# Scalar-engine sum of squares for the input RMS norm during the first projection

A Trainium2 kernel in raw Bass, reviewed for correctness before it was run.

## The reference

~~~python
import jax, jax.numpy as jnp
from jax import lax
import numpy as np
D_MODEL = 2048
BATCH = 1
SEQ = 256
DEPTH = 1
CHUNK = 64
H_A = 8
DK_A = 128
DV_A = 128
D_A = H_A * DK_A
H_B = 8
DH_B = 128
D_B = H_B * DH_B
N_PAST_CHUNKS = 8
BAND = N_PAST_CHUNKS + 1
REL_FUTURE = CHUNK - 1
REL_PAST = 2 * CHUNK - 1
N_REL = REL_FUTURE + REL_PAST + 1
D_FF = -(-8 * D_MODEL // (3 * 256)) * 256
N_IN = 4 * D_A + 3 * D_B + 2 * D_MODEL
EPS = 1e-6
def rms_norm(x, gain):
    xf = x.astype(jnp.float32)
    y = xf * lax.rsqrt(jnp.mean(xf * xf, axis=-1, keepdims=True) + EPS)
    return (y * gain.astype(jnp.float32)).astype(x.dtype)
def hgrn_lower_bounds(lb_logits):
    p = jax.nn.softmax(lb_logits.astype(jnp.float32), axis=0)
    return jnp.cumsum(p, axis=0)[:DEPTH]
def hgrn2_mixer(q, f_logit, i, g, lb, out_gain):
    B, T, _ = q.shape
    n_chunks = T // CHUNK
    f32 = jnp.float32
    lbf = lb.astype(f32)
    f = lbf + (1.0 - lbf) * jax.nn.sigmoid(f_logit.astype(f32))
    log_f = jnp.log(f)
    k = 1.0 - f
    qs = jax.nn.silu(q.astype(f32))
    def to_chunks(t, dh):
        return t.reshape(B, n_chunks, CHUNK, H_A, dh).transpose(1, 0, 3, 2, 4)
    qc, kc, lfc = to_chunks(qs, DK_A), to_chunks(k, DK_A), to_chunks(log_f, DK_A)
    vc = to_chunks(i.astype(f32), DV_A)
    causal = jnp.tril(jnp.ones((CHUNK, CHUNK), dtype=bool))[:, :, None]
    def step(S, inp):
        qj, kj, lfj, vj = inp
        b = jnp.cumsum(lfj, axis=2)
        o_inter = jnp.einsum('bhtk,bhkv->bhtv', qj * jnp.exp(b), S)
        rel = jnp.where(causal, b[:, :, :, None, :] - b[:, :, None, :, :], -jnp.inf)
        decay = jnp.exp(rel)
        scores = jnp.einsum('bhtk,bhsk,bhtsk->bhts', qj, kj, decay)
        o_intra = jnp.einsum('bhts,bhsv->bhtv', scores, vj)
        b_last = b[:, :, -1:, :]
        S_new = jnp.exp(b_last[:, :, 0, :, None]) * S + jnp.einsum(
            'bhsk,bhsv->bhkv', kj * jnp.exp(b_last - b), vj)
        return S_new, o_inter + o_intra
    S0 = jnp.zeros((B, H_A, DK_A, DV_A), f32)
    _, o = lax.scan(step, S0, (qc, kc, lfc, vc))
    o = o.transpose(1, 0, 3, 2, 4).reshape(B, T, H_A, DV_A)
    o = o * lax.rsqrt(jnp.mean(o * o, axis=-1, keepdims=True) + EPS)
    o = o.reshape(B, T, D_A) * out_gain.astype(f32)
    o = o * jax.nn.silu(g.astype(f32))
    return o.astype(q.dtype)
def head_rms_norm(t, gain):
    tf = t.astype(jnp.float32)
    y = tf * lax.rsqrt(jnp.mean(tf * tf, axis=-1, keepdims=True) + EPS)
    return y * gain.astype(jnp.float32)
def chunked_relpos_attention(q, k, v, q_gain, k_gain, rel_bias):
    B, T, _ = q.shape
    n_chunks = T // CHUNK
    def heads(t):
        return t.reshape(B, n_chunks, CHUNK, H_B, DH_B).transpose(0, 3, 1, 2, 4)
    qh = head_rms_norm(heads(q), q_gain)
    kh = head_rms_norm(heads(k), k_gain)
    vh = heads(v).astype(jnp.float32)
    pad = ((0, 0), (0, 0), (N_PAST_CHUNKS, 0), (0, 0), (0, 0))
    band_idx = jnp.arange(n_chunks)[:, None] + jnp.arange(BAND)[None, :]
    k_band = jnp.pad(kh, pad)[:, :, band_idx].reshape(B, H_B, n_chunks, BAND * CHUNK, DH_B)
    v_band = jnp.pad(vh, pad)[:, :, band_idx].reshape(B, H_B, n_chunks, BAND * CHUNK, DH_B)
    q_pos = jnp.arange(n_chunks)[:, None] * CHUNK + jnp.arange(CHUNK)[None, :]
    k_chunk = band_idx - N_PAST_CHUNKS
    k_pos = (k_chunk[:, :, None] * CHUNK + jnp.arange(CHUNK)[None, None, :]).reshape(
        n_chunks, BAND * CHUNK)
    valid = k_pos >= 0
    dist = q_pos[:, :, None] - k_pos[:, None, :]
    rel_idx = jnp.clip(dist, -REL_FUTURE, REL_PAST) + REL_FUTURE
    bias = rel_bias.astype(jnp.float32)[:, rel_idx]
    scale = DH_B ** -0.5
    scores = jnp.einsum('bhnqd,bhnkd->bhnqk', qh, k_band) * scale + bias[None]
    scores = jnp.where(valid[None, None, :, None, :], scores, -jnp.inf)
    p = jax.nn.softmax(scores, axis=-1)
    o = jnp.einsum('bhnqk,bhnkd->bhnqd', p, v_band)
    return o.transpose(0, 2, 3, 1, 4).reshape(B, T, D_B).astype(q.dtype)
def first_inputs(seed: int = 0) -> dict:
    key = jax.random.key(seed)
    ks = jax.random.split(key, 16)
    f32 = jnp.float32
    def nrm(k, shape, scale):
        return jax.random.normal(k, shape, f32) * scale
    return {
        "x": nrm(ks[0], (BATCH, SEQ, D_MODEL), 1.0),
        "w_in": nrm(ks[1], (DEPTH, D_MODEL, N_IN), D_MODEL ** -0.5),
        "b_gate": nrm(ks[2], (DEPTH, 2 * D_MODEL), 0.02),
        "norm_mix": 1.0 + nrm(ks[3], (DEPTH, D_MODEL), 0.02),
        "norm_ffn": 1.0 + nrm(ks[4], (DEPTH, D_MODEL), 0.02),
        "hgrn_lb_logits": nrm(ks[5], (DEPTH + 1, D_A), 0.5),
        "hgrn_out_gain": 1.0 + nrm(ks[6], (DEPTH, D_A), 0.02),
        "q_gain": 1.0 + nrm(ks[7], (DEPTH, DH_B), 0.02),
        "k_gain": 1.0 + nrm(ks[8], (DEPTH, DH_B), 0.02),
        "rel_bias": nrm(ks[9], (DEPTH, H_B, N_REL), 0.1),
        "w_proj_a": nrm(ks[10], (DEPTH, D_A, D_MODEL), D_A ** -0.5),
        "w_proj_b": nrm(ks[11], (DEPTH, D_B, D_MODEL), D_B ** -0.5),
        "w_out": nrm(ks[12], (DEPTH, D_MODEL, D_MODEL), D_MODEL ** -0.5),
        "w_ffn_in": nrm(ks[13], (DEPTH, D_MODEL, 2 * D_FF), D_MODEL ** -0.5),
        "w_ffn_out": nrm(ks[14], (DEPTH, D_FF, D_MODEL), D_FF ** -0.5),
    }
def first_block(x, w_in, b_gate, norm_mix, norm_ffn, hgrn_lb_logits, hgrn_out_gain,
              q_gain, k_gain, rel_bias, w_proj_a, w_proj_b, w_out, w_ffn_in, w_ffn_out):
    lower_bounds = hgrn_lower_bounds(hgrn_lb_logits)
    split_pts = [D_A, 2 * D_A, 3 * D_A, 4 * D_A,
                 4 * D_A + D_B, 4 * D_A + 2 * D_B, 4 * D_A + 3 * D_B]
    for l in range(DEPTH):
        h = rms_norm(x, norm_mix[l])
        proj = jnp.einsum('btd,dn->btn', h, w_in[l])
        q_a, f_a, i_a, g_a, q_b, k_b, v_b, gate_logits = jnp.split(proj, split_pts, axis=-1)
        gates = jax.nn.sigmoid((gate_logits + b_gate[l]).astype(jnp.float32)).astype(x.dtype)
        gate_a, gate_b = jnp.split(gates, 2, axis=-1)
        y_a = hgrn2_mixer(q_a, f_a, i_a, g_a, lower_bounds[l], hgrn_out_gain[l])
        y_b = chunked_relpos_attention(q_b, k_b, v_b, q_gain[l], k_gain[l], rel_bias[l])
        merged = (gate_a * jnp.einsum('btc,cd->btd', y_a, w_proj_a[l])
                  + gate_b * jnp.einsum('btc,cd->btd', y_b, w_proj_b[l]))
        x = x + jnp.einsum('btd,de->bte', merged, w_out[l])
        h = rms_norm(x, norm_ffn[l])
        gate_up = jnp.einsum('btd,df->btf', h, w_ffn_in[l])
        ff_gate, ff_up = jnp.split(gate_up, 2, axis=-1)
        x = x + jnp.einsum('btf,fd->btd', jax.nn.silu(ff_gate) * ff_up, w_ffn_out[l])
    return x
N_MIXERS = 3
EXPAND = 2
D_INNER = EXPAND * D_MODEL
CHUNK_2 = 128
A_GROUPS = 8
A_GROUP_DIM = D_INNER // A_GROUPS
B_GROUPS = 8
B_GROUP_DIM = D_INNER // B_GROUPS
POOL_WINDOWS = (2, 4, 8, 16)
C_GROUPS = len(POOL_WINDOWS)
C_GROUP_DIM = D_INNER // C_GROUPS
def _layers_of_kind(kind):
    return len(range(kind, DEPTH, N_MIXERS))
def rmsnorm(x, g):
    xf = x.astype(jnp.float32)
    y = xf * lax.rsqrt(jnp.mean(xf * xf, axis=-1, keepdims=True) + EPS)
    return (y * g.astype(jnp.float32)).astype(x.dtype)
def gmlp_mixer(h, w_in, v_gain, w_s, b_s):
    bsz, seq, _ = h.shape
    z = h @ w_in
    u, v, gate = jnp.split(z, 3, axis=-1)
    u = jax.nn.gelu(u)
    v = rmsnorm(jax.nn.gelu(v), v_gain)
    vc = v.reshape(bsz, seq // CHUNK_2, CHUNK_2, A_GROUPS, A_GROUP_DIM)
    sv = jnp.einsum('gpq,bnqgc->bnpgc', w_s, vc) + b_s.T[None, None, :, :, None]
    y = u * sv.reshape(bsz, seq, D_INNER)
    return y, gate
def fourier_mixer(h, w_in, w_mix):
    bsz, seq, _ = h.shape
    z = h @ w_in
    xb, gate = jnp.split(z, 2, axis=-1)
    xg = xb.reshape(bsz, seq, B_GROUPS, B_GROUP_DIM).astype(jnp.float32)
    f = jnp.fft.fft2(xg, axes=(1, 3), norm="ortho").real.astype(xb.dtype)
    y = jnp.einsum('bsgc,gcd->bsgd', f, w_mix).reshape(bsz, seq, D_INNER)
    return y, gate
def pool_mixer(h, w_in, w_mix, scale):
    bsz, seq, _ = h.shape
    z = h @ w_in
    xc, gate = jnp.split(z, 2, axis=-1)
    xg = xc.reshape(bsz, seq, C_GROUPS, C_GROUP_DIM)
    t = jnp.arange(seq)
    pooled = []
    for gi, w in enumerate(POOL_WINDOWS):
        xi = xg[:, :, gi, :].astype(jnp.float32)
        csum = jnp.pad(lax.cumsum(xi, axis=1), ((0, 0), (1, 0), (0, 0)))
        lo = jnp.clip(t - w // 2, 0, seq - 1)
        hi = jnp.clip(t + w - 1 - w // 2, 0, seq - 1)
        wsum = jnp.take(csum, hi + 1, axis=1) - jnp.take(csum, lo, axis=1)
        cnt = (hi - lo + 1).astype(jnp.float32)[None, :, None]
        pooled.append(wsum / cnt - xi)
    p = jnp.stack(pooled, axis=2).astype(xc.dtype)
    y = jnp.einsum('bsgc,gcd->bsgd', p, w_mix).reshape(bsz, seq, D_INNER) * scale
    return y, gate
def second_inputs(seed: int = 0) -> dict:
    key = jax.random.key(seed)
    ks = jax.random.split(key, 20)
    na, nb, nc = _layers_of_kind(0), _layers_of_kind(1), _layers_of_kind(2)
    f32 = jnp.float32
    nrm = lambda k, shape, s: jax.random.normal(k, shape, f32) * s
    din = D_MODEL ** -0.5
    dout = D_INNER ** -0.5
    return {
        "x": jax.random.normal(ks[0], (BATCH, SEQ, D_MODEL), f32),
        "a_norm": 1.0 + nrm(ks[1], (na, D_MODEL), 0.05),
        "a_w_in": nrm(ks[2], (na, D_MODEL, 3 * D_INNER), din),
        "a_v_gain": 1.0 + nrm(ks[3], (na, D_INNER), 0.05),
        "a_w_s": nrm(ks[4], (na, A_GROUPS, CHUNK_2, CHUNK_2), 0.5 * CHUNK_2 ** -0.5),
        "a_b_s": 1.0 + nrm(ks[5], (na, A_GROUPS, CHUNK_2), 0.1),
        "a_w_out": nrm(ks[6], (na, D_INNER, D_MODEL), dout),
        "b_norm": 1.0 + nrm(ks[7], (nb, D_MODEL), 0.05),
        "b_w_in": nrm(ks[8], (nb, D_MODEL, 2 * D_INNER), din),
        "b_w_mix": nrm(ks[9], (nb, B_GROUPS, B_GROUP_DIM, B_GROUP_DIM), B_GROUP_DIM ** -0.5),
        "b_w_out": nrm(ks[10], (nb, D_INNER, D_MODEL), dout),
        "c_norm": 1.0 + nrm(ks[11], (nc, D_MODEL), 0.05),
        "c_w_in": nrm(ks[12], (nc, D_MODEL, 2 * D_INNER), din),
        "c_w_mix": nrm(ks[13], (nc, C_GROUPS, C_GROUP_DIM, C_GROUP_DIM), C_GROUP_DIM ** -0.5),
        "c_scale": 1.0 + nrm(ks[14], (nc, D_INNER), 0.1),
        "c_w_out": nrm(ks[15], (nc, D_INNER, D_MODEL), dout),
        "final_norm": 1.0 + nrm(ks[16], (D_MODEL,), 0.05),
    }
def second_block(x, a_norm, a_w_in, a_v_gain, a_w_s, a_b_s, a_w_out,
              b_norm, b_w_in, b_w_mix, b_w_out,
              c_norm, c_w_in, c_w_mix, c_scale, c_w_out, final_norm):
    for i in range(DEPTH):
        kind, j = i % N_MIXERS, i // N_MIXERS
        if kind == 0:
            h = rmsnorm(x, a_norm[j])
            y, gate = gmlp_mixer(h, a_w_in[j], a_v_gain[j], a_w_s[j], a_b_s[j])
            w_out = a_w_out[j]
        elif kind == 1:
            h = rmsnorm(x, b_norm[j])
            y, gate = fourier_mixer(h, b_w_in[j], b_w_mix[j])
            w_out = b_w_out[j]
        else:
            h = rmsnorm(x, c_norm[j])
            y, gate = pool_mixer(h, c_w_in[j], c_w_mix[j], c_scale[j])
            w_out = c_w_out[j]
        x = x + (y * jax.nn.silu(gate)) @ w_out
    return rmsnorm(x, final_norm)
def setup_inputs(seed=0):
    out = dict(first_inputs(seed))
    for name, value in second_inputs(seed + 1).items():
        if name != "x":
            out[name + "_2"] = value
    return out
def reference(
    x, w_in, b_gate, norm_mix, norm_ffn, hgrn_lb_logits, hgrn_out_gain, q_gain, k_gain,
    rel_bias, w_proj_a, w_proj_b, w_out, w_ffn_in, w_ffn_out, a_norm_2, a_w_in_2, a_v_gain_2,
    a_w_s_2, a_b_s_2, a_w_out_2, b_norm_2, b_w_in_2, b_w_mix_2, b_w_out_2, c_norm_2, c_w_in_2,
    c_w_mix_2, c_scale_2, c_w_out_2, final_norm_2,
):
    x = first_block(
        x, w_in, b_gate, norm_mix, norm_ffn, hgrn_lb_logits, hgrn_out_gain, q_gain, k_gain,
        rel_bias, w_proj_a, w_proj_b, w_out, w_ffn_in, w_ffn_out,
    )
    return second_block(
        x, a_norm_2, a_w_in_2, a_v_gain_2, a_w_s_2, a_b_s_2, a_w_out_2, b_norm_2, b_w_in_2,
        b_w_mix_2, b_w_out_2, c_norm_2, c_w_in_2, c_w_mix_2, c_scale_2, c_w_out_2, final_norm_2,
    )
_drawn_inputs = setup_inputs
def setup_inputs(seed=0):
    import zlib
    import numpy as np
    out = dict(_drawn_inputs(seed))
    spreads = {}
    factors = {'b_gate': 8.0,
     'norm_mix': 5.113,
     'norm_ffn': 15.246,
     'hgrn_lb_logits': 2.679,
     'hgrn_out_gain': 7.382,
     'q_gain': 8.0,
     'k_gain': 8.0,
     'rel_bias': 22.373,
     'a_v_gain_2': 59.624,
     'a_norm_2': 8.0,
     'a_b_s_2': 8.0}
    for name, (base, spread) in spreads.items():
        noise = np.random.default_rng([zlib.crc32(name.encode()), seed]).standard_normal(out[name].shape)
        drawn = base * np.exp(spread * noise) if base else spread * noise
        out[name] = __import__('jax').numpy.asarray(drawn.astype(out[name].dtype))
    for name, factor in factors.items():
        out[name] = (out[name] * factor).astype(out[name].dtype)
    return out
~~~

## The kernel before

This version failed with a data race:

~~~text
RaceCondition: Single-core race (core 0)
WRITE(wide_80) without proper synchronization with prior op WRITE(wide_80) which is Activation instruction #16, but this WRITE is only synchronized with Activation instructions through #14.
Prior Instruction I-2297 : ACT Activation out=[dt.float32@wide_80_set:[[2048, 128], [1, 1024]], dt.float32@small_98_set+16:[[64, 128], [1, 1]]] in=[dt.float32@x_tok_54_set:[[4096, 128], [1, 1024]], 0, 1, 0] func=ActivationFunctionType.Square 
Current Instruction I-2314 : ACT Activation out=[dt.float32@wide_80_set:[[2048, 128], [1, 1024]], dt.float32@small_98_set+17:[[64, 128], [1, 1]]] in=[dt.float32@x_tok_54_set+1024:[[4096, 128], [1, 1024]], 0, 1, 0] func=ActivationFunctionType.Square 
~~~

Parts that the change does not touch are left out, as marked.

~~~python
from contextlib import ExitStack
import concourse.bass as bass
from concourse import mybir
ALU = mybir.AluOpType
ACT = mybir.ActivationFunctionType
F32 = mybir.dt.float32
F32R = mybir.dt.float32r
AX_X = mybir.AxisListType.X
P = 128
T = 256
TB = T // P
D = 2048
DT = D // P
H = 8
DH = 128
DM = H * DH
CHUNK = 64
N_REL = 191
REL_FUTURE = CHUNK - 1
FF = 5632
FT = FF // P
E2 = 4096
ET = E2 // P
G = 8
EPS = 1e-6
NEG = -3.0e38
LN_MIN = 2.0 ** -64
NB = 512
UK = 2
RING = 4
LEVELS = 8
MASKED = 7
EXT = 384
WARM = 8
# ... lines 35 to 55 left out
def build(nc, x, w_in, b_gate, norm_mix, norm_ffn, lb_logits, out_gain, q_gain, k_gain, rel_bias,
# ... lines 57 to 59 left out
    with ctx:
# ... lines 61 to 77 left out
        a_lo = new("a_lo", [DT, T], F32R)
        x_tok = new("x_tok", [TB, D])
        gain_fin = at("gain_fin", [1, D], a_at)
        shared = top[0]
        top[0] += 88 * 1024
        KB = 1024
# ... lines 84 to 111 left out
        wide = new("wide", [LEVELS, T])
        wide4 = wide[:].rearrange("p a t -> p (a t)")
        silu_g = wide4[:, 0:TB * NB].rearrange("p (b n) -> p b n", b=TB)
        ff_tok = wide4[:, TB * NB:2 * TB * NB].rearrange("p (b n) -> p b n", b=TB)
        ws_raw = at("ws_raw", [G, P], wide_at + 4 * KB)
        scan_at = top[0]
# ... lines 118 to 149 left out
        mpos = small[:, 42:44]
        ssx2 = small[:, 16:20].rearrange("p (b c) -> p b c", b=TB)
        r_tok = small[:, 44:46]
        pick = small[:, 46:46 + 2 * H - 1]
        r_x = at("r_x", [1, T], total_at)
        gp = ctx.enter_context(nc.psum_tensor("gp", [P, 2, 2, NB], F32))
        mx = ctx.enter_context(nc.psum_tensor("mx", [P, 4, NB], F32))
        turn_a, turn_b = mx[:, 2:4].rearrange("p a n -> p (a n)"), mx[:, 2:4].rearrange("p a (c t) -> p (a c) t", c=2)
        ext = nc.dram_tensor("ext", [H, EXT], F32, kind="Internal").ap()
        hankel = nc.dram_tensor("hankel", [H, P, T], F32, kind="Internal").ap()
        def sem(name):
            return ctx.enter_context(nc.semaphore(name))
# ... lines 162 to 182 left out
        gain_mix_in = sem("gain_mix_in")
        x_squared = sem("x_squared")
        x_summed = sem("x_summed")
        x_rooted = sem("x_rooted")
# ... lines 187 to 237 left out
        fin_squared = sem("fin_squared")
        rows_a = sem("rows_a")
        rows_v = sem("rows_v")
        out_done = sem("out_done")
        a_op, ff_op, y_op = (a_hi, a_lo), (ff_hi, ff_lo), (y_hi, y_lo)
        ya_op, m_op = (ya_hi, ya_lo), (m_hi, m_lo)
        S = [
            Segment(w_in, "T", 2, D, (0, NB), 2 * NB, a_op),
            Segment(w_in, "N", 2, D, (2 * DM, 2 * DM + NB), 4 * DM, a_op),
            Segment(w_in, "T", 3, D, (3 * DM, 3 * DM + NB), 2 * NB, a_op),
            Segment(w_in, "T", 4, D, (7 * DM, 7 * DM + NB), 2 * NB, a_op),
            Segment(w_proj_a, "T", 2, DM, (0, NB), 2 * NB, ya_op),
            Segment(w_proj_b, "T", 2, DM, (0, NB), 2 * NB, a_op),
            Segment(w_out, "N", 2, D, (0, NB), 2 * NB, m_op),
            Segment(w_ffn_in, "N", FF // NB, D, (0, FF), NB, a_op),
            Segment(w_ffn_out, "N", 2, FF, (0, NB), 2 * NB, ff_op),
            Segment(a_w_in, "N", 4, D, (E2, E2 + NB), 2 * NB, a_op),
            Segment(a_w_in, "N", G, D, (0, 2 * E2), NB, a_op),
            Segment(a_w_out, "N", 2, E2, (0, NB), 2 * NB, y_op),
        ]
        QF, IV, GQK, GATES, PROJ_A, PROJ_B, OUT, FFN_IN, FFN_OUT, V_IN, UG_IN, Y_OUT = range(len(S))
        unit0, block0 = [0], [0]
        for s in S:
            unit0.append(unit0[-1] + s.steps * s.pair)
            block0.append(block0[-1] + s.steps * 2)
        OPS = {QF: DT, PROJ_A: H, PROJ_B: H, OUT: DT, FFN_IN: DT, FFN_OUT: FT, V_IN: DT, Y_OUT: ET}
        ALONE = (QF, FFN_IN, FFN_OUT, V_IN, Y_OUT)
        op0, hi0, n, n_hi = {}, {}, 0, 0
        for k in range(len(S)):
            op0[k], hi0[k] = n, n_hi
            n += OPS.get(k, 0)
            n_hi += 0 if k in ALONE else OPS.get(k, 0)
        TURN_H2, TURN_FF, TURN_H3, TURN_Y = 0, 4, 4 + S[FFN_IN].steps, 8 + S[FFN_IN].steps
        def freed(k, i):
            return i + (block0[k] // 2 + 1)
        def after(k, i, units):
            return i * S[k].pair + (unit0[k] + units)
        block = ctx.enter_context(nc.Block())
        @block.sync
        def _(sp):
            def load_x(q):
                cols = slice(q * NB, (q + 1) * NB)
                for b in range(TB):
                    sp.dma_start(x_tok[:, b, cols], x[b * P:(b + 1) * P, cols]).then_inc(x_in[q], 16)
            load_x(0)
            def load(k, i):
                s = S[k]
                for j in range(s.pair):
                    if (k, i) == (0, 0) and j in (2, 4):
                        load_x(j // 2)
                        if j == 4:
                            load_x(3)
                    if (k, i) != (0, 0) or j >= RING:
                        sp.wait_ge(lo_ready, after(k, i, j + 1 - RING))
                    u = j % s.units
                    c = s.first[j // s.units]
                    src = s.w[u * UK * P:(u + 1) * UK * P, bass.ds(i * s.stride + c, NB)]
                    sp.dma_start(raw[:, j % RING], src.rearrange("(k p) n -> p k n", p=P)).then_inc(
                        raw_in[j % RING], 16)
            load(0, 0)
            with sp.Fori(1, S[0].steps) as i:
                load(0, i)
            for k in range(1, len(S)):
                with sp.Fori(0, S[k].steps) as i:
                    load(k, i)
            for c in range(2):
                half = slice(c * D // 2, (c + 1) * D // 2)
                for b, rows in ((1, rows_v), (0, rows_a)):
                    sp.wait_ge(rows, c + 1)
                    sp.dma_start(out[b * P:(b + 1) * P, half], x_tok[:, b, half]).then_inc(out_done, 16)
            sp.wait_ge(out_done, 16 * 2 * TB)
        @block.gpsimd
        def _(pool):
            own = Chain(pool, gp_self)
            own.link(pool.memset(ident[:], 0.0))
            own.link(pool.memset(flip[:], 0.0))
            pool.affine_select(out=ident[:], in_=ident[:], compare_op=ALU.not_equal, fill=1.0, base=0,
                               pattern=[[-1, P]], channel_multiplier=1).then_inc(consts, 1)
            pool.affine_select(out=flip[:], in_=flip[:], compare_op=ALU.not_equal, fill=1.0,
                               base=1 - P, pattern=[[1, P]], channel_multiplier=1).then_inc(consts, 1)
            rows = [(0, 16, norm_ffn, 16), (0, 32, a_norm, 16), (0, 48, b_gate, 32),
                    (0, 80, a_v_gain, 32), (1, 0, lb_logits, 16), (1, 16, out_gain, 8), (1, 24, q_gain, 1),
                    (1, 25, k_gain, 1)]
            for which, r, src, n in rows:
                pool.dma_start(vec_rows[r:r + n, which], src.rearrange("(r n) -> r n", n=P)).then_inc(vec_in, 16)
            pool.dma_start(p_t[0:H, REL_FUTURE + 1:REL_FUTURE + 1 + N_REL], rel_bias).then_inc(rel_in, 16)
            own.link(pool.memset(masks[:], 0.0))
            pool.affine_select(out=masks[:, 0], in_=masks[:, 0], compare_op=ALU.not_equal, fill=1.0,
                               base=0, pattern=[[-1, P]], channel_multiplier=1).then_inc(consts, 1)
            for l in range(MASKED - 1):
                w = 1 << l
                half = masks[:, 1 + l].rearrange("p (b h j) -> p b h j", h=2, j=w)[:, :, 1, :]
                own.link(pool.memset(half, 1.0))
                own.link(pool.affine_select(out=half, in_=half, compare_op=ALU.is_ge, fill=0.0, base=0,
                                            pattern=[[-2 * w, P // (2 * w)], [0, w]], channel_multiplier=1))
                pool.affine_select(out=half, in_=half, compare_op=ALU.is_ge, fill=0.0, base=w - 1,
                                   pattern=[[2 * w, P // (2 * w)], [0, w]],
                                   channel_multiplier=-1).then_inc(consts, 1)
            pool.wait_ge(ext_made, 1)
            pool.dma_start(ext, ext_sb).then_inc(ext_out, 16)
            pool.wait_ge(ext_out, 16)
            pool.dma_start(hankel, bass.AP(ext.tensor, 0, [[EXT, H], [1, P], [1, T]])).then_inc(hankel_out, 16)
            def weigh(h, buf):
                pool.wait_ge(e_ready, h + 1)
                pool.tensor_copy(key_head[buf][:], keys[:, bass.ds(h, 1)].rearrange("p a t -> p (a t)")).then_inc(head_ready, 1)
                for l in range(LEVELS):
                    w = 1 << l
                    two = decay[buf][:, l].rearrange("p (b h j) -> p b h j", h=2, j=w)
                    qh = q_a[:, bass.ds(h, 1)].rearrange("p a (b h j) -> p (a b) h j", h=2, j=w)
                    kh = keys[:, bass.ds(h, 1)].rearrange("p a (b h j) -> p (a b) h j", h=2, j=w)
                    pool.tensor_tensor(two[:, :, 1, :], two[:, :, 1, :], qh[:, :, 1, :], ALU.mult)
                    last = pool.tensor_tensor(two[:, :, 0, :], two[:, :, 0, :], kh[:, :, 0, :], ALU.mult)
                last.then_inc(qk_ready, 1)
            def head_values(h, which):
                pool.wait_ge(pv_done, h + (H * which + 1))
                pool.tensor_copy(v_head[:], val[:, which, :, bass.ds(h * DH, DH)]).then_inc(v_ready, 1)
            pool.wait_ge(pre_ready, 2)
            weigh(0, 0)
            pool.wait_ge(bank_free[1], 1 + block0[IV] // 2 + 1)
            head_values(0, 0)
            with pool.Fori(0, H // 2 - 1) as i:
                weigh(i * 2 + 1, 1)
                head_values(i * 2 + 1, 0)
                weigh(i * 2 + 2, 0)
                head_values(i * 2 + 2, 0)
            weigh(H - 1, 1)
            head_values(H - 1, 0)
            pool.wait_ge(sig_ready, 3)
            pool.tensor_tensor(keys[:], keys[:], g_a[:, 0], ALU.mult).then_inc(silu_ready, 1)
            pool.wait_ge(prod_done, 3 * H + 1)
            pool.wait_ge(hankel_out, 16)
            with pool.Fori(0, H) as h:
                pool.wait_ge(s_done, h + 1)
                pool.dma_start(hank[:], hankel[bass.ds(h, 1)].rearrange("a p t -> p (a t)")).then_inc(hank_in, 16)
                pool.wait_ge(qk_normed, 1)
                pool.tensor_copy(q_head[:], g_a[:, 1, bass.ds(h, 1)].rearrange("p a t -> p (a t)")).then_inc(head_ready, 1)
                head_values(h, 1)
            pool.wait_ge(op_ready, op0[V_IN] + DT)
            pool.dma_start(ws_raw[:], a_w_s.rearrange("g p q -> p g q")).then_inc(ws_in, 16)
            pool.dma_start(bs_all[:].rearrange("p g n -> p (g n)"), a_b_s.partition_broadcast(P)).then_inc(bs_in, 16)
            with pool.Fori(0, G) as g:
                pool.wait_ge(sv_done, g + 1)
                pool.tensor_copy(v_one[:], v_g[:, bass.ds(g, 1)].rearrange("p a b n -> p (a b) n")).then_inc(v_one_in, 1)
            pool.wait_ge(unit_used, unit0[Y_OUT])
            pool.dma_start(gain_fin[:, 0], final_norm.partition_broadcast(P)).then_inc(gain_in, 16)
        @block.scalar
        def _(act):
            own = Chain(act, act_self)
            def split(slot, use, used):
                act.wait_ge(raw_in[slot], use)
                if used is not None:
                    act.wait_ge(unit_used, used)
                act.activation(w_hi[:, slot], raw[:, slot], ACT.Copy).then_inc(hi_ready, 1)
            def step(k, i, evac, last=False, mid=None):
                s = S[k]
                for j in range(s.pair):
                    if not (last and j >= s.pair - RING):
                        n = unit0[k] + RING + j
                        split(j % RING, i * (16 * s.pair // RING) + 16 * (n // RING + 1),
                              after(k, i, j + 1))
                    if j % s.units == s.units - 1:
                        b = j // s.units
                        act.wait_ge(unit_used, after(k, i, j + 1))
                        evac(i, b)
                    if mid is not None:
                        mid(i, j)
            def run(k, evac, per=0, final=False, mid=None, begin=0, end=None):
                steps = (S[k].steps if end is None else end) - final
                if steps - begin == 1:
                    step(k, begin, evac, mid=mid)
                else:
                    with act.Fori(begin, steps) as i:
                        own.enter(i - begin if begin else i, per)
                        step(k, i, evac, mid=mid)
                        own.leave(steps - begin)
                if final:
                    step(k, steps, evac, last=True, mid=mid)
            def none(i, b):
                pass
            act.dma_start(vec_rows[0:DT, 0], norm_mix.rearrange("(r n) -> r n", n=P)).then_inc(gain_mix_in, 16)
            act.wait_ge(warm, 1)
            act.activation(small[:, 62:63], eps_c, ACT.Copy)
            act.wait_ge(vec_ready, 1)
            def x_hi(g):
                act.wait_ge(turned, g + 1)
                for m in (2 * g, 2 * g + 1):
                    ins = act.activation(a_hi[:, m], mx[:, g % 4, (m % 2) * T:(m % 2 + 1) * T], ACT.Copy, scale=col(GAIN_MIX + m))
                ins.then_inc(turned_out, 1)
            for g in range(0, RING, 2):
                x_hi(g)
                x_hi(g + 1)
                split(g, 16, None)
                split(g + 1, 16, None)
            act.sem_inc(o_copied, 1)
            act.sem_inc(exp_done, 1)
            def rms(dst, src, dim):
                return act.activation(dst, src, ACT.Sqrt, scale=1.0 / dim, bias=eps_c[0:dst.shape[0]])
            def x_squares(c):
                half = slice(c * D // 2, (c + 1) * D // 2)
                for b in range(TB):
                    ins = act.activation(wide4[:, b * D // 2:(b + 1) * D // 2], x_tok[:, b, half], ACT.Square,
                                         accum_out=ssx2[:, b, c:c + 1])
                ins.then_inc(x_squared, 1)
            def x_root(i, j):
                if j == 0:
                    x_squares(0)
                if j < 2:
                    x_hi(2 * j + 4)
                    x_hi(2 * j + 5)
                if j == 1:
                    x_squares(1)
                if j == 2:
                    act.wait_ge(x_summed, 1)
                    rms(rx, ssx, D).then_inc(x_rooted, 1)
                if j == 5:
                    act.wait_ge(lb_max, 1)
                    act.activation(lbw[:, 2:4], lbw[:, 2:4], ACT.Exp).then_inc(lb_exp, 1)
            run(QF, none, mid=x_root, end=1)
            run(QF, none, begin=1)
            act.wait_ge(x_inverse, 1)
            def copied(k):
                for b in range(2):
                    act.wait_ge(bank_free[b], 1 + block0[k + 1] // 2)
            def decay_exp(h, buf):
                act.wait_ge(z_ready, h + 1)
                act.activation(decay[buf][:], decay[buf][:], ACT.Exp).then_inc(e_ready, 1)
            def hgrn_first(i, j):
                if j == 0:
                    copied(QF)
                    act.activation(wide[:], q_a, ACT.Sigmoid).then_inc(sig_ready, 1)
                if j == 1:
                    act.activation(f_a, f_a, ACT.Sigmoid).then_inc(sig_ready, 1)
                if j == 4:
                    act.wait_ge(pre_ready, 1)
                    act.activation(f_a, f_a, ACT.Ln).then_inc(ln_ready, 1)
                if j == 11:
                    decay_exp(0, 0)
            def val_out(i, b):
                for t in range(TB):
                    ins = act.activation(val[:, bass.ds(i, 1), t, b * NB:(b + 1) * NB].rearrange("p a n -> p (a n)"), gp[:, b, t],
                                         ACT.Copy, scale=rx[:, t:t + 1])
                ins.then_inc(bank_free[b], 1)
            run(IV, val_out, mid=hgrn_first, end=1)
            run(IV, val_out, begin=1)
            def cross_copy(h):
                act.wait_ge(prod_done, h * 3 + 4)
                act.wait_ge(pv_done, h + 1)
                act.activation(p_t[:, P:2 * P], mx[:, 3, 0:P], ACT.Copy).then_inc(cross_copied, 1)
            def hgrn(i, j):
                h, u, b = i * 2 + j // 8, j % 8, j // 8
                if u == 2 and not (isinstance(i, int) and b == 1):
                    decay_exp(h + 1, 1 - b)
                if u == 5:
                    cross_copy(h)
                if u == 7:
                    act.wait_ge(pv_done, h + 2)
                    act.activation(q_a[:, bass.ds(h, 1)].rearrange("p a t -> p (a t)"), mx[:, 3, T:2 * T], ACT.Copy).then_inc(o_copied, 1)
            run(GQK, none, mid=hgrn)
            def gate_sigmoid(i, tile0):
                for m in range(4):
                    one = gates[:, bass.ds(tile0 + m, 1)]
                    ins = act.activation(one, one, ACT.Sigmoid, bias=vec[:, 0, bass.ds(tile0 + (B_GATE + m), 1)])
                ins.then_inc(gates_ready, 1)
            def gates_before(i, half):
                act.wait_ge(bank_free[half], i + (block0[GATES] // 2 + 1))
                gate_sigmoid(i, i * 8 + (4 * half - 8))
            def squares(r):
                if r:
                    act.wait_ge(ms_done, r)
                act.activation(wide[:], (q_a, q_b, k_b)[r], ACT.Square).then_inc(sq_ready, 1)
            def hgrn_end(i, j):
                hgrn(i + 3, j)
                if j == 15:
                    copied(GQK)
                    act.wait_ge(o_copied, H + 1)
                    squares(0)
            def norms(i, j):
                if j in (3, 7):
                    squares(j // 4 + 1)
                for r in range(3):
                    if j == 4 * r + 1:
                        act.wait_ge(ms_done, r + 1)
                        rms(part[0:H], mx[0:H, 2, 0:T], DH).then_inc(rstd_ready, 1)
                if j == 0:
                    act.activation(keys[:], g_a[:, 0], ACT.Sigmoid).then_inc(sig_ready, 1)
                if j in (0, 13):
                    gates_before(i, j // 13)
                if j == 8:
                    act.wait_ge(mixer_ready, 1)
                    act.activation(ya_hi[:], q_a, ACT.Copy).then_inc(op_hi, H)
            def attention(i, j):
                h, u = (i - 2) * 4 + j // 4, j % 4
                if u == 0:
                    act.wait_ge(max_done, h + 1)
                    act.activation(p_n[:, 0:P], mx[:, 0, 0:P], ACT.Exp, bias=mneg[:, 0:1], accum_out=psum_[:, 0:1])
                    act.activation(p_n[:, P:3 * P], mx[:, 0, P:3 * P], ACT.Exp, bias=mneg[:, 1:2],
                                   accum_out=psum_[:, 1:2]).then_inc(exp_done, 1)
                if j in (1, 9):
                    gates_before(i, j // 8)
                if u == 2:
                    act.wait_ge(pt_done, h + 1)
                    act.activation(p_t[:], mx[:, 1, 0:3 * P], ACT.Copy).then_inc(pt_copied, 1)
                if u == 3:
                    act.wait_ge(pv_done, h + (H + 2))
                    act.activation(g_a[:, 1, bass.ds(h, 1)].rearrange("p a t -> p (a t)"), mx[:, 3, T:2 * T], ACT.Copy).then_inc(o_copied, 1)
            run(GATES, none, mid=hgrn_end, end=1)
            run(GATES, none, mid=norms, begin=1, end=2)
            run(GATES, none, mid=attention, begin=2)
            act.wait_ge(unit_used, unit0[PROJ_A])
            act.wait_ge(o_copied, 2 * H + 1)
            for c in range(2):
                act.activation(a_hi[:, 4 * c:4 * c + 4], q_b[:, 4 * c:4 * c + 4], ACT.Copy).then_inc(op_hi, 4)
            def last_gates(i, j):
                if j == 2:
                    for b in range(2):
                        act.wait_ge(bank_free[b], block0[GATES] // 2 + 1 + S[GATES].steps)
                    gate_sigmoid(i, i * 4 + (2 * DT - 8))
            run(PROJ_A, none, mid=last_gates)
            def merged(i, b):
                act.wait_ge(evac_v, i * 2 + (b + 1))
                act.activation(m_hi[:, bass.ds(i * 8 + 4 * b, 4)], gates[:, bass.ds(i * 8 + 4 * b, 4)], ACT.Copy).then_inc(op_hi, 4)
            run(PROJ_B, merged)
            def squared(k, i, b):
                act.wait_ge(bank_free[b], freed(k, i + 1))
                n = 2 * i + b
                for t in range(TB):
                    ins = act.activation(wide4[:, t * NB:(t + 1) * NB], x_tok[:, t, n * NB:(n + 1) * NB], ACT.Square,
                                         accum_out=ssf[:, t, n:n + 1])
                if n == 3:
                    ins.then_inc(sq_ready, 1)
            def stat_hi(n, turn, gain):
                act.wait_ge(tile_turned, turn + n + 1)
                for m in range(4):
                    ins = act.activation(a_hi[:, 4 * n + m], turn_b[:, m], ACT.Copy, scale=col(gain + 4 * n + m))
                ins.then_inc(tile_hi, 1)
            def residual(k, turn, gain):
                def evac(i, b):
                    if (i, b) != (1, 1):
                        squared(k, i, b)
                def mid(i, j):
                    units = S[k].units
                    if j % units == 1 and (i, j) != (0, 1):
                        stat_hi(2 * i + j // units - 1, turn, gain)
                return evac, mid
            def norm_root(i, j):
                if j == 4:
                    act.wait_ge(sums2, 1)
                    rms(r_tok, tot, D).then_inc(rstd_ready, 1)
            out_evac, out_hi = residual(OUT, TURN_H2, GAIN_FFN)
            run(OUT, out_evac, mid=out_hi, end=1)
            run(OUT, out_evac, mid=out_hi, begin=1)
            def ffn(i, b):
                if b == 0:
                    act.wait_ge(bank_free[1], freed(FFN_IN, i))
                    for t in range(TB):
                        ins = act.activation(silu_g[:, t], gp[:, 0, t], ACT.Silu, scale=r_tok[:, t:t + 1])
                    ins.then_inc(bank_free[0], 1)
            def ff_split(i):
                act.wait_ge(tile_turned, i + (TURN_FF + 1))
                act.activation(ff_hi[:, bass.ds(i * 4, 4)].rearrange("p a t -> p (a t)"), turn_a, ACT.Copy).then_inc(tile_hi, 1)
            def ffn_first(i, j):
                if j == 0:
                    squared(OUT, 1, 1)
                if j == 1:
                    stat_hi(3, TURN_H2, GAIN_FFN)
                norm_root(i, j)
                if j == 6:
                    act.wait_ge(scale_ready, 1)
            def ffn_mid(i, j):
                if j == 1:
                    ff_split(i - 1)
            run(FFN_IN, ffn, mid=ffn_first, end=1)
            run(FFN_IN, ffn, mid=ffn_mid, begin=1)
            fo_evac, fo_hi = residual(FFN_OUT, TURN_H3, GAIN_A)
            def fo_first(i, j):
                if j == 1:
                    ff_split(S[FFN_IN].steps - 1)
                fo_hi(i, j)
            run(FFN_OUT, fo_evac, mid=fo_first, end=1)
            run(FFN_OUT, fo_evac, mid=fo_hi, begin=1)
            def v_first(i, j):
                if j == 0:
                    squared(FFN_OUT, 1, 1)
                if j == 1:
                    stat_hi(3, TURN_H3, GAIN_A)
                if j == 4:
                    act.wait_ge(sums2, 2)
                    rms(r_tok, tot, D).then_inc(rstd_ready, 1)
                if j == 6:
                    act.wait_ge(scale_ready, 2)
            def v_out(i, b):
                for t in range(TB):
                    dst = v_g[:, bass.ds(i * 2 + b, 1), t].rearrange("p a n -> p (a n)")
                    own.link(act.activation(dst, gp[:, b, t], ACT.Gelu_apprx_tanh, scale=r_tok[:, t:t + 1]))
                for t in range(TB):
                    dst = v_g[:, bass.ds(i * 2 + b, 1), t].rearrange("p a n -> p (a n)")
                    ins = act.activation(wide4[:, t * NB:(t + 1) * NB], dst, ACT.Square,
                                         accum_out=ssv[:, t, bass.ds(i * 2 + b, 1)])
                own.link(ins)
                act.sem_inc(bank_free[b], 1)
            run(V_IN, v_out, mid=v_first, end=1)
            run(V_IN, v_out, per=6, begin=1)
            act.sem_inc(sums, 1)
            act.wait_ge(sums2, 3)
            rms(rv, tot, E2).then_inc(rstd_ready, 1)
# ... lines 643 to 665 left out
            def fin(i, b):
                for t in range(TB):
                    act.wait_ge(evac_v, 5 + 2 * (2 * i + b) + t)
                    ins = act.activation(wide4[:, t * NB:(t + 1) * NB], x_tok[:, t, (2 * i + b) * NB:(2 * i + b + 1) * NB],
                                         ACT.Square, accum_out=ssf[:, t, 2 * i + b:2 * i + b + 1])
                own.link(ins)
                act.sem_inc(fin_squared, 1)
            run(Y_OUT, fin, final=True, mid=y_last)
            act.wait_ge(sums2, 4)
            rms(rf, tot, D).then_inc(rstd_ready, 1)
            act.wait_ge(scale_ready, 3)
            for c in range(2):
                half = x_tok[:, 0, c * D // 2:(c + 1) * D // 2]
                act.activation(half, half, ACT.Copy, scale=rf[:, 0:1]).then_inc(rows_a, 1)
        @block.vector
        def _(dve):
# ... lines 682 to 724 left out
            for g in range(0, RING, 2):
# ... lines 726 to 728 left out
                split(g + 1, g + 2)
            dve.sem_inc(p_ready, 1)
            dve.sem_inc(sv_used, 1)
            dve.sem_inc(w_ready, 1)
            def scaled(dst, b, factors):
                dve.tensor_tensor(dst, gp[:, b].rearrange("p a (c t) -> p (a c) t", c=2), factors[:].broadcast_to([P, 4, T]),
                                  ALU.mult).then_inc(bank_free[b], 1)
            def channel_vectors():
# ... lines 737 to 743 left out
                own.link(dve.tensor_scalar(gq_c, vec[:, 1, Q_GAIN:Q_GAIN + 1], DH ** -0.5, None, ALU.mult))
                dve.sem_inc(vec_ready, 1)
                own.link(dve.tensor_copy(ident_r[:], ident[:, 0:H]))
                l0, l1 = vec[:, 1, LB0:LB0 + H], vec[:, 1, LB1:LB1 + H]
# ... lines 748 to 756 left out
            def x_inverse_(i, j):
# ... lines 758 to 760 left out
                if j == 1:
                    dve.wait_ge(x_squared, 2)
                    dve.tensor_reduce(ssx, ssx2, AX_X, ALU.add).then_inc(x_summed, 1)
                if j == 4:
                    channel_vectors()
# ... lines 766 to 908 left out
            def proj_b(i, b):
                ga = gates[:, bass.ds(i * 8 + 4 * b, 4)].rearrange("p (a c) t -> p a (c t)", a=2)
                gb = gates[:, bass.ds(i * 8 + (DT + 4 * b), 4)].rearrange("p (a c) t -> p a (c t)", a=2)
                own.link(dve.tensor_tensor(gb, gp[:, b], gb, ALU.mult))
                dve.sem_inc(bank_free[b], 1)
                own.link(dve.tensor_tensor(ga, ga, gb, ALU.add))
                dve.sem_inc(evac_v, 1)
                dve.wait_ge(op_hi, i * 8 + (hi0[OUT] + 4 * b + 4))
                four = bass.ds(i * 8 + 4 * b, 4)
# ... lines 918 to 929 left out
            def residual(k, turn, gain):
                def evac(i, b):
                    n = 2 * i + b
                    for t in range(TB):
                        xn = x_tok[:, t, n * NB:(n + 1) * NB]
                        ins = dve.tensor_tensor(xn, gp[:, b, t], xn, ALU.add)
                    ins.then_inc(bank_free[b], 1)
# ... lines 937 to 941 left out
            def mean_square(r):
                dve.wait_ge(sq_ready, 4 + r)
                own.link(dve.tensor_reduce(tot, ssf, AX_X, ALU.add))
                dve.sem_inc(sums2, 1)
            def token_scale(r):
                dve.wait_ge(rstd_ready, 4 + r)
# ... lines 948 to 993 left out
            own.link(dve.tensor_reduce(tot, ssv, AX_X, ALU.add))
            dve.sem_inc(sums2, 1)
            dve.wait_ge(rstd_ready, 6)
            own.link(dve.reciprocal(rv, rv))
# ... lines 998 to 1032 left out
            def fin(i, b):
                for t in range(TB):
                    xf = x_tok[:, t, (2 * i + b) * NB:(2 * i + b + 1) * NB]
                    own.link(dve.tensor_tensor(xf, gp[:, b, t], xf, ALU.add))
                    dve.sem_inc(evac_v, 1)
                dve.sem_inc(bank_free[b], 1)
            def times_gain(n):
                dve.wait_ge(fin_squared, n + 1)
                cols = slice(n * NB, (n + 1) * NB)
                return dve.tensor_tensor(x_tok[:, :, cols], x_tok[:, :, cols], gain_fin[:, :, cols].broadcast_to([P, TB, NB]), ALU.mult)
            def fin_gain(i, j):
                if (i, j) == (0, 2):
# ... lines 1045 to 1054 left out
            own.link(dve.tensor_reduce(tot, ssf, AX_X, ALU.add))
            dve.sem_inc(sums2, 1)
            own.link(times_gain(3))
            dve.wait_ge(rstd_ready, 7)
            own.link(dve.reciprocal(rf, rf))
            dve.sem_inc(scale_ready, 1)
            for c in range(2):
                half = x_tok[:, 1, c * D // 2:(c + 1) * D // 2]
                dve.tensor_scalar(half, half, rf[:, 1:2], None, ALU.mult).then_inc(rows_v, 1)
        @block.tensor
        def _(pe):
# ... lines 1066 to 1111 left out
            def turn_in(q):
                pe.wait_ge(x_in[q], 16 * TB)
                for g in (2 * q, 2 * q + 1):
                    if g >= 4:
                        pe.wait_ge(op_ready, 2 * (g - 3))
                    for b in range(TB):
                        for m in (2 * g, 2 * g + 1):
                            ins = pe.transpose(mx[:, g % 4, (m % 2) * T + b * P:(m % 2) * T + (b + 1) * P],
                                               x_tok[:, b, m * P:(m + 1) * P], ident[:])
                    ins.then_inc(turned, 1)
            def turn_vectors():
# ... lines 1123 to 1127 left out
            for credit in (prod_done, pv_done, s_done, sv_done):
                pe.sem_inc(credit, 1)
            def x_spread_(i, j):
                if j == 0:
# ... lines 1132 to 1235 left out
            def turn_x(k, i, b, done):
                pe.wait_ge(bank_free[b], freed(k, i + 1))
                n = 2 * i + b
                turn(lambda t, m: x_tok[:, t, n * NB + m * P:n * NB + (m + 1) * P], done + 4 * n)
            def turn_ff(i):
                pe.wait_ge(bank_free[1], freed(FFN_IN, i + 1))
# ... lines 1242 to 1303 left out
def kernel(**inputs):
# ... lines 1305 to 1309 left out
    def given(name):
        a = np.ascontiguousarray(inputs[name])
        arrays[name + "_in"] = a
        return nc.dram_tensor(name + "_in", a.shape, F32, kind="ExternalInput").ap()
    one = lambda name: given(name)[0]
    out = nc.dram_tensor("result", [1, T, D], F32, kind="ExternalOutput").ap()
# ... lines 1316 to 1323 left out
~~~

## The change

The input's RMS statistic is taken in two column halves while the first projection's weights stream in. ScalarE squares each half of `x_tok` into the scratch tensor `wide` and keeps only the row sums in `ssx2`. Each square now goes through the engine's own chain, so ScalarE sees it complete before it reuses the scratch. `x_squared` is then raised once per half, and VectorE folds the two partial sums into `ssx`.

~~~diff
--- before.py
+++ after.py
@@ -434,11 +434,11 @@
                 return act.activation(dst, src, ACT.Sqrt, scale=1.0 / dim, bias=eps_c[0:dst.shape[0]])
             def x_squares(c):
                 half = slice(c * D // 2, (c + 1) * D // 2)
                 for b in range(TB):
-                    ins = act.activation(wide4[:, b * D // 2:(b + 1) * D // 2], x_tok[:, b, half], ACT.Square,
-                                         accum_out=ssx2[:, b, c:c + 1])
-                ins.then_inc(x_squared, 1)
+                    own.link(act.activation(wide4[:, b * D // 2:(b + 1) * D // 2], x_tok[:, b, half], ACT.Square,
+                                            accum_out=ssx2[:, b, c:c + 1]))
+                act.sem_inc(x_squared, 1)
             def x_root(i, j):
                 if j == 0:
                     x_squares(0)
                 if j < 2:
~~~

## The check

The check is the build for the chip, then a run in the instruction-level simulator with its race detector on. The run must end, and the outputs must be finite and agree with the reference within bounds. The ways it can end:

A. it passes
B. a data race: two accesses to the same memory (SBUF, PSUM or DRAM) that nothing orders, a PSUM bank conflict among them
C. a semaphore race: a wait that different increments can meet, or an increment or clear that is not ordered with a wait and can change what the wait sees
D. deadlock or hang: instructions wait on each other for ever, whether the build finds the cycle, the simulator stops, or the run times out
E. NaN or inf turns up in an output or on the way
F. wrong values: finite, but they differ from the reference by more than the check allows
G. a read of memory that was never written or still holds another tile's data, or an access out of bounds
H. the build refuses the kernel: no space, an operand or instruction that the hardware rules do not allow, or a check of the builder such as low-precision accumulation
I. the chip stops the program with an error

## The review, before the run

**The reported race.** `x_squares(0)` and `x_squares(1)` both write `wide4[:, 0:1024]` for b=0 and `wide4[:, 1024:2048]` for b=1. They run at j=0 and j=1 of the first QF step. The ordinary split and `unit_used` traffic lags by `RING` = 4 units, so at j=1 it cannot cover a write made at j=0. This fits "through #14" against prior #16.

With `own.link(...)` on each activation, ScalarE waits on `act_self` after every square. All four writes are then ordered, for b=0 and b=1 alike.

**Semaphore counts.**
- `act.sem_inc(x_squared, 1)` follows the links, so it cannot fire before the squares have landed. `v_out` and `fin` use the same idiom of link then `sem_inc`.
- `x_squared` gets one increment per call and reaches 2. VectorE waits `dve.wait_ge(x_squared, 2)`. ScalarE is the only incrementer visible.

**Chain bookkeeping.** `Chain` itself is not shown, so this place needs care.
- `run(QF, none, mid=x_root, end=1)` has `steps - begin == 1`, so it calls `step` directly with integer `i`. The four new links are straight-line code, outside any `own.enter`.
- Later loops with `per=0` contain no links.
- The V_IN loop declares `per=6`. `v_out` links 2+1 times per half and has two halves per step, which is 6. The four earlier links only shift its base. That base was already nonzero, because the peeled V_IN step makes 6 links.
- `Y_OUT` has `steps - final` = 1, so its links are straight-line too.

**Reads of `x_tok`.** Half 0 needs x_in[0] and x_in[1]. `x_hi(0)` to `x_hi(3)` waited for `turned` up to 4, and PE raises those counts only after `pe.wait_ge(x_in[q], 16 * TB)`. Half 1 comes after `x_hi(7)`, so `turned` is 8 and all four quarters have arrived. `load_x(2)` and `load_x(3)` are issued at j=4, before the first `lo_ready` wait.

**Deadlock.** The new waits depend only on completed ScalarE instructions. VectorE's wait at j=1 needs ScalarE's mid at j=1. ScalarE's wait on `x_summed` comes at j=2. `unit_used` ≥ 3 there depends on units split earlier, so no cycle shows.

**Layout and numerics.** `ssx2` is columns 16:20 viewed as [b, c]. Reducing the innermost axis adds the two halves per token block. `wide` holds 8×256 = 2048 columns, exactly two slices of 1024. `rms` divides by D once, on the total.

**Later use of the same memory.**
- The Sigmoid into `wide` at IV follows the linked squares.
- A later write to `x_tok` by VectorE follows its wait on `x_squared`.
- Any later reuse of columns 16:20 by ScalarE follows `x_summed`.

**Other unlinked scratch writes.** `squared` writes `wide4[:, 0:1024]` without a link, so it was checked for the same fault.
- Consecutive calls in OUT are 8 units apart (j=7, j=15). At j=15 `unit_used` ≥ 16 covers the split made at j=11, which is later than j=7.
- The deferred `squared(OUT, 1, 1)` at FFN_IN j=0 waits for unit 0 of FFN_IN, whose split was made at j=12 of OUT, later than j=7.
- `silu_g` at j=7 of FFN_IN waits for unit 7, split at j=3, later than that deferred square.

These are all covered.

**Later counts.** `sq_ready` is 3, then 4 and 5. `rstd_ready` is 3, then 4, 5, 6 and 7. `sums2` runs 1 to 4. The `op_hi` base for OUT is 16. All match their waits.

**Least trusted place.** This is the code after j=1 in QF, which the earlier run never reached: `x_rooted`, the reciprocal, the PE spread of `r_x`, and the aliasing of columns 16:20 with hidden fields of `small`. Much of it lies in omitted lines, so a second race there is the main remaining risk.

A 0.69, B 0.14, C 0.02, D 0.05, E 0.01, F 0.05, G 0.02, H 0.01, I 0.01

Forecast: A

## The result

The version read memory that it had not written, or went out of bounds.

~~~text
RuntimeError: Attempt to read data for sbuf tensor v_g_72 (id: 29) accessed memory that's potentially conflicting with
  - ff_hi_70 (line 63, 
~~~

## The repair

A later version passed the same check. Against the failing version:

~~~diff
--- before.py
+++ after.py
@@ -369,18 +369,19 @@
             with pool.Fori(0, H) as h:
                 pool.wait_ge(s_done, h + 1)
                 pool.dma_start(hank[:], hankel[bass.ds(h, 1)].rearrange("a p t -> p (a t)")).then_inc(hank_in, 16)
                 pool.wait_ge(qk_normed, 1)
                 pool.tensor_copy(q_head[:], g_a[:, 1, bass.ds(h, 1)].rearrange("p a t -> p (a t)")).then_inc(head_ready, 1)
                 head_values(h, 1)
             pool.wait_ge(op_ready, op0[V_IN] + DT)
             pool.dma_start(ws_raw[:], a_w_s.rearrange("g p q -> p g q")).then_inc(ws_in, 16)
             pool.dma_start(bs_all[:].rearrange("p g n -> p (g n)"), a_b_s.partition_broadcast(P)).then_inc(bs_in, 16)
+            pool.wait_ge(sums, 1)
             with pool.Fori(0, G) as g:
                 pool.wait_ge(sv_done, g + 1)
                 pool.tensor_copy(v_one[:], v_g[:, bass.ds(g, 1)].rearrange("p a b n -> p (a b) n")).then_inc(v_one_in, 1)
             pool.wait_ge(unit_used, unit0[Y_OUT])
             pool.dma_start(gain_fin[:, 0], final_norm.partition_broadcast(P)).then_inc(gain_in, 16)
         @block.scalar
         def _(act):
             own = Chain(act, act_self)
             def split(slot, use, used):
~~~

## Why

**The fault is in the GpSimd stream, not in the changed lines.** After the attention loop, GpSimd runs:

- `pool.wait_ge(op_ready, op0[V_IN] + DT)`
- two `dma_start` calls, neither waited for there
- `with pool.Fori(0, G) as g:`
- `pool.wait_ge(sv_done, g + 1)`
- `pool.tensor_copy(v_one[:], v_g[:, bass.ds(g, 1)]...)`

Up to the copy of trip 0, nothing in this sequence waits for `v_g` to be written.

**The first wait speaks of V_IN's inputs.** From `OPS`, `op0[V_IN]` is 16+8+8+16+16+44 = 108, so the wait is for 124. That is the last of the 16 operand tiles that V_IN reads. V_IN's output comes later. A V_IN block contracts over D = 2048, which is 8 units of `UK * P` = 256 rows, so its sum cannot be complete before the last operand tile exists. Only then can `v_out`, which runs at j = 7, write block 0 of `v_g` with its Gelu. The 124th `op_ready` therefore always comes before the first write of `v_g`.

**The second wait is met by a credit.** On trip g = 0 it asks for `sv_done` ≥ 1. The tensor engine supplies that at its start: `for credit in (prod_done, pv_done, s_done, sv_done): pe.sem_inc(credit, 1)`. The credit says that `v_one` may be overwritten. It says nothing about `v_g`.

So on trip 0 GpSimd can copy `v_g[:, 0]` while ScalarE has yet to run its Gelu. The bytes there last belonged to `ff_hi`, the FFN operand that shares the space, and the simulator refuses the read: `v_g_72` "potentially conflicting with" `ff_hi_70`. The message does not name the reader. The other printed reader, the Square in `v_out`, follows Gelu writes that `own.link` has already waited for.

**The repair** adds one line before the loop, `pool.wait_ge(sums, 1)`. ScalarE raises `sums` after both `run(V_IN, ...)` calls. V_IN has 4 steps of two blocks, so all 8 blocks (`i * 2 + b`) are then written, and each Gelu was linked before its block ended. This orders the copy behind the data on every trip. It is a cure, and the passing run shows that it adds no deadlock. The rest of its diff is context.

**The change under review has nothing to do with this failure.** The GpSimd lines are the same before and after it. The earlier run had stopped on the `wide` race in the first projection, long before this loop. The links stay in the version that passed with the race detector on, so they did cure that race.

**Not settled.** Trips g ≥ 1 need `sv_done` increments that the tensor engine gives later, so they may already have been ordered behind V_IN. A wait covering block 0 alone might have been enough (not run).

## On a chip

Yes: the engines run in parallel and only semaphores order them (the Trainium skill, "Trainium Architecture — The Big Picture"), so by the code GpSimd could copy old `ff_hi` bytes into `v_one`. Group 0 of the spatial mix would then most likely be wrong, with no error raised. No chip run is shown.

## The review in hindsight

The review was right about the change: the links cured the reported race, and its counts for `x_squared` hold. It also saw that the earlier run had stopped early and that later code was unproven.

It then narrowed that risk to "the code after j=1 in QF" and the omitted lines, and named a second race there as the main remaining risk. The fault lay in printed lines. "Later counts" lists `sq_ready`, `rstd_ready`, `sums2` and `op_hi`, and ends "All match their waits." It leaves out `sv_done`, and no step asks who writes `v_g` before GpSimd reads it.

The printed code held a direct comparison. `head_values` also waits on a credited semaphore, `pv_done`, and before its first call stands `pool.wait_ge(bank_free[1], 1 + block0[IV] // 2 + 1)`, an increment that `val_out` gives after it writes `val`. The `v_g` loop has only `op_ready`, a count of V_IN's inputs. With the credit line for `sv_done` beside it, trip 0 has no wait on the producer. G was given 0.02.

## What to carry to other kernels

When a fix lets a run go further, review every later stage as if it had never run, the unchanged lines included. For each cross-engine read, name the wait that proves the data was written. A wait that a starting credit can meet says nothing about whether the data was written, so look for a separate wait on the producer before trip 0 of such a loop, and check what orders the later trips. A wait that says a stage's inputs are ready does not order a read of that stage's output.
